# A change to a kernel

A Trainium2 kernel in Tile. Each change is traced through the code before it is run; then its result is given, and at the end why.

## The inputs

From the reference program:

~~~python
D_MODEL = 1024
BATCH = 1
SEQ = 256
DEPTH = 4
N_MIXERS = 3
SB_HEADS = 16
SB_HEAD_DIM = D_MODEL // SB_HEADS
SB_Q_BLOCK = 128
CONV_WIDTH = 3
GLA_HEADS = 4
GLA_DK = D_MODEL // 2
GLA_DV = D_MODEL
GLA_DK_HEAD = GLA_DK // GLA_HEADS
GLA_DV_HEAD = GLA_DV // GLA_HEADS
GLA_GATE_RANK = 16
GLA_GATE_NORMALIZER = 16.0
GLA_CHUNK = 64
D_FF = 4 * D_MODEL
RMS_EPS = 1e-6
kernel_name = "hybrid_sb_conv_gla_sqrelu_sandwich"
_drawn_inputs = setup_inputs
def setup_inputs(seed: int = 0) -> dict:
    key = jax.random.key(seed)
    ks = jax.random.split(key, 16)
    n_sb = (DEPTH + 2) // 3
    n_conv = (DEPTH + 1) // 3
    n_gla = DEPTH // 3
    f32 = jnp.float32
    def nrm(k, shape, scale):
        return jax.random.normal(k, shape, f32) * scale
    d_in_gla = 2 * GLA_DK + 2 * GLA_DV + GLA_GATE_RANK
    return {
        "x": nrm(ks[0], (BATCH, SEQ, D_MODEL), 1.0),
        "norm_gains": 1.0 + nrm(ks[1], (DEPTH, 4, D_MODEL), 0.02),
        "sb_w_qkv": nrm(ks[2], (n_sb, D_MODEL, 3 * D_MODEL), D_MODEL ** -0.5),
        "sb_w_o": nrm(ks[3], (n_sb, D_MODEL, D_MODEL), D_MODEL ** -0.5),
        "conv_w_in": nrm(ks[4], (n_conv, D_MODEL, 3 * D_MODEL), D_MODEL ** -0.5),
        "conv_w": nrm(ks[5], (n_conv, CONV_WIDTH, D_MODEL), CONV_WIDTH ** -0.5),
        "conv_w_out": nrm(ks[6], (n_conv, D_MODEL, D_MODEL), D_MODEL ** -0.5),
        "gla_w_in": nrm(ks[7], (n_gla, D_MODEL, d_in_gla), D_MODEL ** -0.5),
        "gla_w_gate_up": nrm(ks[8], (n_gla, GLA_GATE_RANK, GLA_DK), GLA_GATE_RANK ** -0.5),
        "gla_b_gate": nrm(ks[9], (n_gla, GLA_DK), 0.1),
        "gla_head_norm": 1.0 + nrm(ks[10], (n_gla, GLA_HEADS, GLA_DV_HEAD), 0.02),
        "gla_w_o": nrm(ks[11], (n_gla, GLA_DV, D_MODEL), GLA_DV ** -0.5),
        "ffn_w_up": nrm(ks[12], (DEPTH, D_MODEL, D_FF), D_MODEL ** -0.5),
        "ffn_w_down": nrm(ks[13], (DEPTH, D_FF, D_MODEL), D_FF ** -0.5),
    }
def setup_inputs(seed=0):
    import zlib
    import numpy as np
    out = dict(_drawn_inputs(seed))
    spreads = {}
    factors = {'gla_b_gate': 2.887, 'gla_head_norm': 6.915}
    for name, (base, spread) in spreads.items():
        noise = np.random.default_rng([zlib.crc32(name.encode()), seed]).standard_normal(out[name].shape)
        drawn = base * np.exp(spread * noise) if base else spread * noise
        out[name] = __import__('jax').numpy.asarray(drawn.astype(out[name].dtype))
    for name, factor in factors.items():
        out[name] = (out[name] * factor).astype(out[name].dtype)
    return out
~~~

## The kernel

This version passes the check below.

~~~python
from contextlib import ExitStack
import numpy as np
import concourse.bass as bass
import concourse.tile as tile
from concourse import mybir
from concourse._compat import with_exitstack
F32 = mybir.dt.float32
F32R = mybir.dt.float32r
I32 = mybir.dt.int32
AF = mybir.ActivationFunctionType
ALU = mybir.AluOpType
PSUM = bass.MemoryType.PSUM
P = 128
D = 1024
UNIT = 1024
KT = D // P
SEQ = 256
NT = SEQ // P
DFF = 4096
DEPTH = 4
EPS = 1e-6
NEG = -1.0e30
LEVELS = [64, 32, 16, 8, 4, 2, 1]
HEADS = 4
NP = 8
C_ID, C_TRI, C_MSK, C_A = 0, 128, 256, 512
C_END = C_A + 16 * 128
M_LEV, M_DIAG, M_END = 0, 7 * 64, 7 * 64 + 128
def shape_constants():
    cf = np.zeros((P, C_END), np.float32)
    i = np.arange(P)
    cf[:, C_ID:C_ID + P] = np.eye(P)
    cf[:, C_TRI:C_TRI + P] = np.where(i[:, None] >= i[None, :], -1.0, 0.0)
    cf[:, C_MSK:C_MSK + P] = np.where(i[:, None] >= i[None, :], NEG, 0.0)
    cf[:, C_MSK + P:C_MSK + 2 * P] = cf[:, C_MSK:C_MSK + P]
    ci = np.zeros((P, M_END), np.int32)
    j, t = i[:, None], i[None, :]
    for n, s in enumerate(LEVELS):
        mid = (t // (2 * s)) * (2 * s) + s
        up = (t >= mid) & (j >= mid) & (j <= t)
        low = (t < mid) & (j > t) & (j < mid)
        for c in (C_A, C_A + 8 * P):
            cf[:, c + n * P:c + (n + 1) * P] = (up | low).astype(np.float32)
        uppers = i[(i // s) % 2 == 1]
        same = (i[:, None] // (2 * s)) == (uppers[None, :] // (2 * s))
        lower = ((i // s) % 2 == 0)[:, None]
        ci[:, M_LEV + n * 64:M_LEV + (n + 1) * 64] = (same & lower).astype(np.int32)
    cf[:, C_A + 7 * P:C_A + 8 * P] = (j > t).astype(np.float32)
    cf[:, C_A + 15 * P:C_A + 16 * P] = (j <= t).astype(np.float32)
    ci[:, M_DIAG:M_DIAG + P] = np.eye(P, dtype=np.int32)
    return cf, ci
@with_exitstack
def hybrid_kernel(ctx: ExitStack, tc: tile.TileContext, x, norm_gains, sb_w_qkv, sb_w_o,
                  conv_w_in, conv_w, conv_w_out, gla_w_in, gla_w_gate_up, gla_b_gate,
                  gla_head_norm, gla_w_o, ffn_w_up, ffn_w_down, const_f, const_i, out,
                  phases=None, LA=6, RAW=5, RING=9, SLOTS=20, HP=400, AP=200, EP=200, XP=-40, TP=(400, -80),
                  F1=5.9, F2=1.3, G0=2.0, G1=2.0, LAG=1, PS=2,
                  DEC=([(0, 0), (0, 1), (0, 2), (0, 3), (1, 3), (1, 0)], [(1, 1), (1, 2)])):
    nc = tc.nc
    all_phases = []
    for l in range(DEPTH):
        all_phases += [(("sb", "conv", "gla")[l % 3], l), ("ffn", l)]
    if phases is None:
        phases = all_phases
    def pool(name, bufs, **kw):
        return ctx.enter_context(tc.tile_pool(name=name, bufs=bufs, **kw))
    cp = pool("const", 1)
    rawp = pool("raw", RAW)
    hip = pool("hi", RING)
    lop = pool("lo", RING)
    slots = pool("slots", SLOTS)
    smp = pool("sm", 16)
    accp = pool("accp", 4, space=PSUM)
    cnt = [0]
    def nm(s):
        cnt[0] += 1
        return f"{s}{cnt[0]}"
    def T(pl, shape, dt, tag):
        return pl.tile(shape, dt, tag=tag, name=nm(tag))
    def small(n=1):
        return T(smp, [P, 8], F32, "sm")[:, 0:n]
    def acc_tile():
        return T(accp, [P, 1024], F32, "acc")
    def wk_tile():
        return acc_tile()[:, 0:512]
    def slot(shape=(P, 1024), dt=F32):
        return T(slots, list(shape), dt, "s")
    def scratch():
        return slot()
    def mm(o, l, r, start, stop):
        nc.tensor.matmul(out=o, lhsT=l, rhs=r, start=start, stop=stop, skip_group_check=True)
    nc.scalar.preload_act_table_set("natural_log_exp_and_others")
    h = []
    xv = x.rearrange("b (t p) d -> (b t) p d", p=P)
    for t in range(NT):
        ht = T(cp, [P, D], F32, f"h{t}")
        h.append(ht)
    for cs in (slice(0, 512), slice(512, D)):
        nc.sync.dma_start(out=h[0][:, cs], in_=xv[0][:, cs])
    cfl = T(cp, [P, C_A], F32, "cf")
    nc.scalar.dma_start(out=cfl[:, 0:P], in_=const_f[:, 0:P])
    ident = cfl[:, C_ID:C_ID + P]
    cr = T(cp, [P, C_A], F32R, "cr")
    ident_r, tri_r, msk_r = cr[:, C_ID:C_ID + P], cr[:, C_TRI:C_TRI + P], cr[:, C_MSK:C_MSK + 2 * P]
    mones = T(cp, [P, P], F32, "mones")
    nc.vector.memset(mones, -1.0)
    ones_r = T(cp, [P, P], F32R, "onesr")
    nc.vector.tensor_copy(out=ones_r, in_=mones)
    mhalf = T(cp, [P, 8], F32, "mhalf")
    nc.vector.memset(mhalf, -0.5)
    plan = []
    index = {}
    def add(key, w, k0, n, c0, b):
        a = UNIT // b
        for j in range(n // a):
            index[(key, j)] = len(plan)
            plan.append(((key, j), rows(w, k0 + j * a, a, c0, b), b))
    def rows(w, k0, n, c0, c):
        return w[k0 * P:(k0 + n) * P, c0:c0 + c].rearrange("(a p) c -> p a c", p=P)
    XG = 2
    for kind, l in phases:
        if kind == "ffn":
            for g in range(8):
                if g < XG:
                    if g == 0:
                        for j in range(4):
                            for gg in range(XG):
                                add((l, "up", gg, j), ffn_w_up[l], 2 * j, 2, 512 * gg, 512)
                else:
                    for k in range(2):
                        add((l, "up", g, k), ffn_w_up[l], 0, 8, 512 * g + 256 * k, 256)
                if g >= 2:
                    add((l, "dn", g - 2), ffn_w_down[l], 4 * (g - 2), 4, 0, 1024)
            for g in (6, 7):
                add((l, "dn", g), ffn_w_down[l], 4 * g, 4, 0, 1024)
        elif kind == "sb":
            w = sb_w_qkv[l // 3]
            add((l, "v"), w, 0, 8, 2048, 1024)
            for g in range(4):
                add((l, "q", g), w, 0, 8, 256 * g, 256)
                add((l, "k", g), w, 0, 8, 1024 + 256 * g, 256)
            add((l, "o"), sb_w_o[l // 3], 0, 8, 0, 1024)
        elif kind == "conv":
            w = conv_w_in[0]
            add((l, "b"), w, 0, 8, 0, 1024)
            for g in range(4):
                add((l, "c", g), w, 0, 8, 1024 + 256 * g, 256)
                add((l, "u", g), w, 0, 8, 2048 + 256 * g, 256)
            add((l, "o"), conv_w_out[0], 0, 8, 0, 1024)
        else:
            w = gla_w_in[0]
            add((l, "v"), w, 0, 8, 1024, 1024)
            for i in range(2):
                for g in range(2):
                    add((l, "qk"[i], g), w, 0, 8, 512 * i + 256 * g, 256)
            add((l, "g"), w, 0, 8, 2048, 1024)
            add((l, "o"), gla_w_o[0], 0, 8, 0, 1024)
    ready = {}
    emitted = [0]
    def emit_upto(n):
        while emitted[0] < min(n, len(plan)):
            key, view, b = plan[emitted[0]]
            raw = T(rawp, [P, UNIT], F32, "raw")
            nc.sync.dma_start(out=raw.rearrange("p (a b) -> p a b", b=b), in_=view)
            hi = T(hip, [P, UNIT], F32R, "hi")
            lo = T(lop, [P, UNIT], F32R, "lo")
            for j in range(PS):
                cs = slice(j * UNIT // PS, (j + 1) * UNIT // PS)
                nc.scalar.copy(out=hi[:, cs], in_=raw[:, cs])
                nc.vector.tensor_tensor(out=lo[:, cs], in0=raw[:, cs], in1=hi[:, cs].bitcast(F32), op=ALU.subtract)
            ready[key] = (hi.rearrange("p (a b) -> p a b", b=b), lo.rearrange("p (a b) -> p a b", b=b))
            emitted[0] += 1
    def need(key, j=0):
        emit_upto(index[(key, j)] + 1 + LA)
        return ready[(key, j)]
    gains = {}
    def gain(l, i, eng=None):
        if (l, i) not in gains:
            gt = slot()
            (eng or nc.sync).dma_start(out=gt, in_=norm_gains[l:l + 1, i, :].broadcast_to([P, D]))
            gains[(l, i)] = gt
        return gains[(l, i)]
    def split(hi, lo, src):
        nc.scalar.copy(out=hi, in_=src)
        nc.vector.tensor_tensor(out=lo, in0=src, in1=hi.bitcast(F32), op=ALU.subtract)
    def rstd_of(ss, n=1, more=None):
        r = small(n)
        v = small(n)
        if more is None:
            nc.gpsimd.tensor_scalar(out=v, in0=ss, scalar1=EPS, scalar2=None, op0=ALU.add)
        else:
            nc.gpsimd.tensor_scalar(out=v, in0=ss, scalar1=more, scalar2=EPS, op0=ALU.add, op1=ALU.add)
        nc.gpsimd.tensor_tensor(out=r, in0=v, in1=mhalf[:, 0:n], op=ALU.pow)
        return r
    def sumsq(src):
        ss = small()
        nc.scalar.activation(out=scratch()[:, 0:src.shape[1]], in_=src, func=AF.Square, scale=1.0 / 32.0, accum_out=ss)
        return ss
    def add_norm(accs, l, i, t, dst=None):
        g = gain(l, i)
        ag = scratch()
        ss = []
        c = 0
        for a in accs:
            cs = slice(c, c + a.shape[1])
            c += a.shape[1]
            ss.append(sumsq(a))
            nc.vector.tensor_tensor(out=ag[:, cs], in0=a, in1=g[:, cs], op=ALU.mult)
        r = rstd_of(ss[0], 1, *ss[1:])
        for n, cs in enumerate([slice(0, D)] if dst is None else [slice(0, 512), slice(512, D)]):
            nc.vector.scalar_tensor_tensor(out=h[t][:, cs], in0=ag[:, cs], scalar=r, in1=h[t][:, cs], op0=ALU.mult, op1=ALU.add)
            if dst is not None:
                (nc.sync, nc.scalar)[n].dma_start(out=dst[:, cs], in_=h[t][:, cs])
    xt = T(cp, [P, KT, 2, SEQ], F32R, "xt")
    xth, xtl = xt[:, :, 0, :], xt[:, :, 1, :]
    def transposes(src, dst, n):
        for j in range(n):
            nc.tensor.transpose(out=dst[:, j * P:(j + 1) * P], in_=src[:, j * P:(j + 1) * P], identity=ident)
    def pre_norm(l, i, t, first=False):
        g = gain(l, i)
        xn = scratch()
        if first:
            r = rstd_of(sumsq(h[t][:, 0:512]), 1, sumsq(h[t][:, 512:D]))
        else:
            ss = sumsq(h[t])
            nc.vector.tensor_tensor(out=xn, in0=h[t], in1=g, op=ALU.mult)
            r = rstd_of(ss)
        for half in range(2):
            cs = slice(half * 512, (half + 1) * 512)
            xh = xn[:, cs]
            if first:
                nc.vector.scalar_tensor_tensor(out=xh, in0=h[t][:, cs], scalar=r, in1=g[:, cs], op0=ALU.mult, op1=ALU.mult)
            else:
                nc.vector.tensor_scalar(out=xh, in0=xh, scalar1=r, scalar2=None, op0=ALU.mult)
        return xn
    def turned(xn, t):
        w = acc_tile()
        transposes(xn, w, 8)
        return banks(w)
    def spread(ws, t):
        for half, w in enumerate(ws):
            wv = w.rearrange("p (a b) -> p a b", b=P)
            sl = (slice(None), slice(4 * half, 4 * half + 4), slice(t * P, (t + 1) * P))
            split(xth[sl], xtl[sl], wv)
    def banks(acc):
        return [acc[:, 0:512], acc[:, 512:1024]]
    def x_stat(acc, lh, ll, units, first, last):
        for _ in x_stat_steps(acc, lh, ll, units, first, last):
            pass
    def x_stat_steps(acc, lh, ll, units, first, last):
        nk = len(units)
        for k, ws in enumerate(units):
            st, sp = first and k == 0, last and k == nk - 1
            for n, (wh, wl) in enumerate(ws):
                mm(acc[n], lh[k], wh, st, False)
            for n, (wh, wl) in enumerate(ws):
                mm(acc[n], lh[k], wl, False, False)
            for n, (wh, wl) in enumerate(ws):
                mm(acc[n], ll[k], wh, False, sp)
            yield 0.65 * len(ws)
    def xs(t):
        ts = slice(t * P, (t + 1) * P)
        return [xth[:, k, ts] for k in range(KT)], [xtl[:, k, ts] for k in range(KT)]
    def wide(key, j):
        hi, lo = need(key, j)
        return [(hi[:, 0, n * 512:(n + 1) * 512], lo[:, 0, n * 512:(n + 1) * 512]) for n in range(2)]
    def x_proj_steps(acc, t, key):
        lh, ll = xs(t)
        for j in range(KT):
            yield from x_stat_steps(banks(acc), lh[j:], ll[j:], [wide(key, j)], j == 0, j == KT - 1)
    def x_proj(t, key):
        acc = acc_tile()
        for _ in x_proj_steps(acc, t, key):
            pass
        return acc
    def w_stat_steps(o, key):
        for k in range(KT):
            hi, lo = need(key, k // 4)
            for j in range(2):
                cs = slice(j * P, (j + 1) * P)
                bank = o[:, j * 512:(j + 1) * 512]
                mm(bank, hi[:, k % 4, cs], xt[:, k, :, :].rearrange("p c s -> p (c s)"), k == 0, False)
                mm(bank[:, SEQ:2 * SEQ], lo[:, k % 4, cs], xth[:, k, :], False, k == KT - 1)
            yield 0.69
    def w_stat(o, key):
        for _ in w_stat_steps(o, key):
            pass
    def parts_of(o):
        v = o.rearrange("p (j c s) -> p j c s", j=2, c=2)
        return v[:, :, 0, :], v[:, :, 1, :]
    def pair(ap):
        return ap.rearrange("p (a b) -> p a b", b=SEQ)
    def w_sum(o, out, small_out, scale=None):
        lead, small_ = parts_of(o)
        if scale is None:
            nc.scalar.copy(out=pair(small_out), in_=small_)
            nc.vector.tensor_tensor(out=pair(out), in0=lead, in1=pair(small_out), op=ALU.add)
        else:
            nc.scalar.activation(out=pair(small_out), in_=small_, func=AF.Copy, scale=scale)
            nc.vector.scalar_tensor_tensor(out=pair(out), in0=lead, scalar=scale, in1=pair(small_out),
                                           op0=ALU.mult, op1=ALU.add)
    class Fill:
        def __init__(self, *gens):
            self.gens = list(gens)
        def __call__(self, us=None):
            while self.gens and (us is None or us > 0.15):
                try:
                    us_ = next(self.gens[0])
                    if us is not None:
                        us -= us_
                except StopIteration:
                    self.gens.pop(0)
    def u_pair():
        return slot((P, 4, SEQ), F32R), slot((P, 4, SEQ), F32R)
    def out_proj_steps(l, us, finish):
        for t in range(NT):
            acc = acc_tile()
            ts = slice(t * P, (t + 1) * P)
            for j in range(KT):
                yield from x_stat_steps(banks(acc), [us[j // 4][0][:, j % 4, ts]], [us[j // 4][1][:, j % 4, ts]],
                                        [wide((l, "o"), j)], j == 0, j == KT - 1)
            finish([acc], t)
    def out_proj(l, us, finish):
        Fill(out_proj_steps(l, us, finish))()
    def ffn(l, finish, final=False):
        us = {}
        accs = [None, None]
        parts = {}
        def up_x():
            prs = [u_pair() for _ in range(XG)]
            for g in range(XG):
                us[g] = prs[g]
            for t in range(NT):
                acc = acc_tile()
                lh, ll = xs(t)
                for k in range(4):
                    un = [need((l, "up", g, k)) for g in range(XG)]
                    ws = [[(hi[:, a, :], lo[:, a, :]) for hi, lo in un] for a in range(2)]
                    x_stat(banks(acc), lh[2 * k:], ll[2 * k:], ws, k == 0, k == 3)
                r = scratch()
                nc.scalar.activation(out=r, in_=acc, func=AF.Relu)
                s = scratch()
                nc.vector.tensor_tensor(out=s, in0=r, in1=r, op=ALU.mult)
                w = acc_tile()
                transposes(s, w, 8)
                for g in range(XG):
                    sl = (slice(None), slice(0, 4), slice(t * P, (t + 1) * P))
                    split(us[g][0][sl], us[g][1][sl], banks(w)[g].rearrange("p (a b) -> p a b", b=P))
        def up_w(g):
            us[g] = u_pair()
            for k in range(2):
                w = acc_tile()
                w_stat(w, (l, "up", g, k))
                ys = scratch()
                y, s = ys[:, 0:512], ys[:, 512:1024]
                w_sum(w, y, s)
                nc.vector.scalar_tensor_tensor(out=s, in0=y, scalar=0.0, in1=y, op0=ALU.max, op1=ALU.mult)
                split(us[g][0][:, 2 * k:2 * k + 2, :].rearrange("p a b -> p (a b)"),
                      us[g][1][:, 2 * k:2 * k + 2, :].rearrange("p a b -> p (a b)"), s)
        def down(g, ts_):
            for k in range(4):
                for t in ts_:
                    if accs[t] is None:
                        accs[t] = acc_tile()
                        parts[t] = banks(accs[t])
                        if final and t == NT - 1:
                            parts[t][1] = acc_tile()[:, 0:512]
                    sl = slice(t * P, (t + 1) * P)
                    x_stat(parts[t], [us[g][0][:, k, sl]], [us[g][1][:, k, sl]], [wide((l, "dn", g), k)],
                           g == 0 and k == 0, g == 7 and k == 3)
        up_x()
        for g in range(XG, 8):
            up_w(g)
            if g >= 2:
                down(g - 2, (0, 1))
        for t in range(NT):
            if final and t == NT - 1:
                for n in range(2):
                    for g in (6, 7):
                        for k in range(4):
                            sl = slice(t * P, (t + 1) * P)
                            x_stat(parts[t][n:], [us[g][0][:, k, sl]], [us[g][1][:, k, sl]],
                                   [wide((l, "dn", g), k)[n:n + 1]], False, g == 7 and k == 3)
            else:
                down(6, (t,))
                down(7, (t,))
            finish(parts[t] if final and t == NT - 1 else [accs[t]], t)
    def sb(l, finish):
        qpad = []
        for i in range(4):
            q = slot((P, 2, 2, SEQ), F32R)
            nc.gpsimd.memset(q.bitcast(F32), 0.0)
            qpad.append(q)
        vs = []
        if l == 0:
            accs = [acc_tile() for _ in range(NT)]
            gens = [x_proj_steps(accs[t], t, (l, "v")) for t in range(NT)]
            for j in range(KT + LAG):
                for t in range(NT):
                    if 0 <= j - LAG * t < KT:
                        next(gens[t])
        for t in range(NT):
            acc = accs[t] if l == 0 else x_proj(t, (l, "v"))
            v = slot()
            if t == 0:
                nc.vector.tensor_copy(out=v, in_=acc)
            else:
                nc.scalar.copy(out=v, in_=acc)
            vs.append(v)
        us = [u_pair(), u_pair()]
        def qk_steps(g, res):
            w = acc_tile()
            yield from w_stat_steps(w, (l, "q", g))
            qs = []
            ys = scratch()
            wv = pair(ys[:, 0:512])
            with tc.high_priority(offset=EP):
                w_sum(w, ys[:, 0:512], ys[:, 512:1024])
                for j in range(2):
                    q = qpad[(2 * g + j) % 4]
                    for hd in range(2):
                        rs = slice(64 * hd, 64 * hd + 64)
                        nc.scalar.activation(out=q[rs, 0, hd, :], in_=wv[rs, j, :], func=AF.Copy, scale=0.125)
                        nc.vector.scalar_tensor_tensor(out=q[rs, 1, hd, :], in0=wv[rs, j, :], scalar=0.125,
                                                       in1=q[rs, 0, hd, :].bitcast(F32), op0=ALU.mult, op1=ALU.subtract)
                    qs.append(q)
            w = acc_tile()
            yield from w_stat_steps(w, (l, "k", g))
            k = slot((P, 2, 512), F32R)
            ys = scratch()
            with tc.high_priority(offset=EP):
                w_sum(w, ys[:, 0:512], ys[:, 512:1024])
                split(k[:, 0, :], k[:, 1, :], ys[:, 0:512])
            res[g] = (qs, k)
        def logits(pairs):
            res = []
            for q, k in pairs:
                z = acc_tile()
                z0, z1 = z[:, 0:512], z[:, 512:768]
                z0v = z0.rearrange("p (a b) -> p a b", b=SEQ)
                mm(z0v[:, :, 0:P], ident_r, msk_r.rearrange("p (a b) -> p a b", b=P), True, False)
                mm(z1, ident_r, msk_r, True, False)
                for a, b in ((0, 0), (0, 1), (1, 0)):
                    mm(z0, k[:, a, 0:P], q[:, b, :, :].rearrange("p a b -> p (a b)"), False, False)
                for a, b in ((0, 0), (0, 1), (1, 0)):
                    mm(z1, k[:, a, P:2 * P], q[:, b, :, P:2 * P], False, False)
                res.append((z, scratch()[:, 0:768], scratch()[:, 0:768], slot((P, 768), F32R), slot((P, 768), F32R)))
            for z, a, sp, sh, sl in res:
                nc.scalar.activation(out=a, in_=z[:, 0:768], func=AF.Abs)
            for z, a, sp, sh, sl in res:
                nc.scalar.activation(out=a, in_=a, func=AF.Exp, scale=-1.0)
            for z, a, sp, sh, sl in res:
                nc.scalar.activation(out=a, in_=a, func=AF.Ln, bias=1.0)
                nc.vector.scalar_tensor_tensor(out=sp, in0=z[:, 0:768], scalar=0.0, in1=a, op0=ALU.max, op1=ALU.add)
            for z, a, sp, sh, sl in res:
                nc.scalar.copy(out=sh, in_=sp)
                nc.vector.tensor_tensor(out=sl, in0=sp, in1=sh.bitcast(F32), op=ALU.subtract)
            return [(z, sh, sl) for z, a, sp, sh, sl in res]
        def suffix(zs):
            wts = []
            for z, sh, sl in zs:
                z0, z1 = z[:, 0:512], z[:, 512:768]
                z0v = z0.rearrange("p (a b) -> p a b", b=SEQ)
                for n, s in enumerate((sh, sl)):
                    s1 = s[:, 512:768]
                    mm(z1, tri_r, s1, False, n == 1)
                    mm(z0, tri_r, s[:, 0:512], False, False)
                    mm(z0v[:, :, P:2 * P], ones_r, s1.rearrange("p (a b) -> p a b", b=P), False, n == 1)
                wt = scratch()[:, 0:768]
                nc.scalar.activation(out=wt, in_=z[:, 0:768], func=AF.Exp)
                wts.append((z, wt))
            return wts
        def mixed(pr, zw):
            z, wt = zw
            o = z[:, 768:1024]
            for hd in range(2):
                rows_ = slice(64 * hd, 64 * hd + 64)
                vc = slice(pr * P + 64 * hd, pr * P + 64 * hd + 64)
                mm(o[rows_, 0:SEQ], vs[0][:, vc], wt[:, hd * SEQ:(hd + 1) * SEQ], True, False)
                mm(o[rows_, P:SEQ], vs[1][:, vc], wt[:, 512 + hd * P:512 + (hd + 1) * P], False, True)
            split(us[pr // 4][0][:, pr % 4, :], us[pr // 4][1][:, pr % 4, :], o)
        rest_of_constants()
        qkv = {}
        Fill(qk_steps(0, qkv))()
        proj = out_proj_steps(l, us, finish)
        for g in range(4):
            qs, k = qkv[g]
            fill = Fill(qk_steps(g + 1, qkv)) if g < 3 else Fill(proj)
            with tc.high_priority(offset=AP):
                zs = logits([(qs[0], k[:, :, 0:SEQ]), (qs[1], k[:, :, SEQ:512])])
            fill(F1)
            with tc.high_priority(offset=XP):
                ws = suffix(zs)
            fill(F2)
            with tc.high_priority(offset=AP):
                mixed(2 * g, ws[0])
            fill(None if g < 3 else 0)
            with tc.high_priority(offset=AP):
                mixed(2 * g + 1, ws[1])
        fill()
    def conv(l, finish):
        cw = T(cp, [P, 3, KT], F32, "cw")
        nc.gpsimd.dma_start(out=cw, in_=conv_w[0].rearrange("i (k p) -> p i k", p=P))
        bt = [slot((P, 4, SEQ)) for _ in range(2)]
        bs = []
        for t in range(NT):
            acc = x_proj(t, (l, "b"))
            b = scratch()
            nc.scalar.copy(out=b, in_=acc)
            bs.append(b)
        def turn(t):
            for half in range(2):
                w = wk_tile()
                transposes(bs[t][:, half * 512:], w, 4)
                nc.vector.tensor_copy(out=bt[half][:, :, t * P:(t + 1) * P], in_=w.rearrange("p (a b) -> p a b", b=P))
        turn(0)
        us = [u_pair(), u_pair()]
        for g in range(4):
            w = acc_tile()
            w_stat(w, (l, "c", g))
            cs = scratch()
            c, y = cs[:, 0:512], cs[:, 512:1024]
            w_sum(w, c, y)
            if g == 0:
                turn(1)
            w = acc_tile()
            w_stat(w, (l, "u", g))
            us_ = scratch()
            w_sum(w, us_[:, 0:512], us_[:, 512:1024])
            hp = slot((P, 2, SEQ + 2))
            nc.gpsimd.memset(hp[:, :, 0:2], 0.0)
            nc.vector.tensor_tensor(out=hp[:, :, 2:SEQ + 2], in0=pair(us_[:, 0:512]), in1=pair(c), op=ALU.mult)
            for j in range(2):
                f = 2 * g + j
                yj = y[:, j * SEQ:(j + 1) * SEQ]
                nc.scalar.activation(out=yj, in_=hp[:, j, 0:SEQ], func=AF.Copy, scale=cw[:, 0, f:f + 1])
                for i in (1, 2):
                    nc.vector.scalar_tensor_tensor(out=yj, in0=hp[:, j, i:i + SEQ], scalar=cw[:, i, f:f + 1],
                                                   in1=yj, op0=ALU.mult, op1=ALU.add)
            btv = bt[g // 2][:, 2 * (g % 2):2 * (g % 2) + 2, :].rearrange("p a b -> p (a b)")
            yb = scratch()[:, 0:512]
            nc.vector.tensor_tensor(out=yb, in0=y, in1=btv, op=ALU.mult)
            sl = (slice(None), slice(2 * (g % 2), 2 * (g % 2) + 2), slice(None))
            split(us[g // 2][0][sl].rearrange("p a b -> p (a b)"), us[g // 2][1][sl].rearrange("p a b -> p (a b)"), yb)
        out_proj(l, us, finish)
    def gla(l, finish):
        dma = nc.sync.dma_start
        wg = slot((P, 512))
        nc.gpsimd.memset(wg, 0.0)
        dma(out=wg[0:16, :], in_=gla_w_gate_up[0])
        dma(out=wg[32:33, :], in_=gla_b_gate)
        alr = slot((P, KT, 16))
        dma(out=alr, in_=rows(gla_w_in[0], 0, 8, 3072, 16))
        alw = [slot((P, KT, P), F32R) for _ in range(2)]
        for a in alw:
            nc.gpsimd.memset(a.bitcast(F32), 0.0)
        split(alw[0][:, :, 0:16], alw[1][:, :, 0:16], alr)
        amats = []
        for t in range(NT):
            st = slot((P, 8 * P))
            dma(out=st, in_=const_f[:, C_A + 8 * P * t:C_A + 8 * P * (t + 1)])
            am = slot((P, 8 * P), F32R)
            nc.vector.tensor_copy(out=am, in_=st)
            amats.append(am.rearrange("p (a b) -> p a b", b=P))
        vs = []
        for t in range(NT):
            acc = x_proj(t, (l, "v"))
            v = slot()
            nc.scalar.copy(out=v, in_=acc)
            vs.append(v)
        w = wk_tile()
        for k in range(KT):
            mm(w[:, 0:SEQ], alw[0][:, k, :], xth[:, k, :], k == 0, False)
            mm(w[:, 0:SEQ], alw[0][:, k, :], xtl[:, k, :], False, False)
            mm(w[:, 0:SEQ], alw[1][:, k, :], xth[:, k, :], False, k == KT - 1)
        alT = slot((P, SEQ))
        with tc.high_priority(offset=AP):
            nc.scalar.copy(out=alT, in_=w[:, 0:SEQ])
            nc.gpsimd.memset(alT[32:33, :], 1.0)
        qk4 = [slot((P, HEADS, SEQ)) for _ in range(2)]
        def qk_unit(i, g):
            w = acc_tile()
            yield from w_stat_steps(w, (l, ("q", "k")[i], g))
            o = qk4[i][:, 2 * g:2 * g + 2, :].rearrange("p a b -> p (a b)")
            w_sum(w, o, scratch()[:, 0:512], float(P) ** -0.5 if i == 0 else None)
        Fill(qk_unit(0, 0))()
        ghl = [slot((P, NT, 512), F32R) for _ in range(2)]
        with tc.high_priority(offset=AP):
            w = acc_tile()
            for t in range(NT):
                mm(w[:, t * 512:(t + 1) * 512], alT[:, t * P:(t + 1) * P], wg, True, True)
            a, lg = scratch(), scratch()
            nc.scalar.activation(out=a, in_=w, func=AF.Abs)
            nc.scalar.activation(out=a, in_=a, func=AF.Exp, scale=-1.0)
            nc.scalar.activation(out=a, in_=a, func=AF.Ln, bias=1.0)
            nc.vector.scalar_tensor_tensor(out=lg, in0=w, scalar=0.0, in1=a, op0=ALU.min, op1=ALU.subtract)
            split(*(g.rearrange("p a b -> p (a b)") for g in ghl), lg)
        es = {}
        def decays(t, pr):
            acc = acc_tile()
            av = acc.rearrange("p (h l b) -> p h l b", h=HEADS, l=2)
            for hd in range(HEADS):
                for n in range(2):
                    mm(av[:, hd, :, :], ghl[n][:, t, hd * P:(hd + 1) * P], amats[t][:, 2 * pr:2 * pr + 2, :], n == 0, n == 1)
            e = slot()
            nc.scalar.activation(out=e, in_=acc, func=AF.Exp, scale=1.0 / 16.0)
            es[(t, pr)] = e.rearrange("p (h l b) -> p h l b", h=HEADS, l=2)
        fill = Fill(qk_unit(0, 1), qk_unit(1, 0), qk_unit(1, 1))
        fill(5.2)
        for t, pr in DEC[0]:
            decays(t, pr)
            fill(1.4)
        fill()
        cif = slot((P, M_END), I32)
        dma(out=cif, in_=const_i)
        hn = slot()
        dma(out=hn, in_=gla_head_norm.rearrange("a h d -> a (h d)").broadcast_to([P, D]))
        q4, k4 = qk4
        def diagonal(t):
            ts = slice(t * P, (t + 1) * P)
            pt = slot((P, HEADS, P))
            nc.gpsimd.memset(pt, 0.0)
            w = wk_tile()
            for hd in range(HEADS):
                mm(w[:, hd * P:(hd + 1) * P], k4[:, hd, ts], q4[:, hd, ts], True, True)
            dm = cif[:, M_DIAG:M_DIAG + P].rearrange("p (a b) -> p a b", a=1).broadcast_to([P, HEADS, P])
            nc.vector.copy_predicated(out=pt, mask=dm, data=w.rearrange("p (a b) -> p a b", b=P))
            return pt
        def weigh(t, pr):
            ts = slice(t * P, (t + 1) * P)
            ev = es[(t, pr)]
            for lv in range(2):
                n = 2 * pr + lv
                e = ev[:, :, lv, :]
                if n == 7:
                    nc.vector.tensor_tensor(out=e, in0=e, in1=(k4, q4)[t][:, :, ts], op=ALU.mult)
                else:
                    s = LEVELS[n]
                    for half, src in ((0, k4), (1, q4)):
                        def vw(ap):
                            return ap.rearrange("p h (b x s) -> p h b x s", x=2, s=s)[:, :, :, half, :]
                        nc.vector.tensor_tensor(out=vw(e), in0=vw(e), in1=vw(src[:, :, ts]), op=ALU.mult)
        def level_scores(t, pr, pt):
            ev = es[(t, pr)]
            sw = wk_tile()
            for lv in range(2):
                n = 2 * pr + lv
                if n == 7:
                    continue
                s = LEVELS[n]
                so = sw[:, lv * 256:(lv + 1) * 256].rearrange("p (h c) -> p h c", h=HEADS)
                for hd in range(HEADS):
                    mu = ev[:, hd, lv, :].rearrange("p (b x s) -> p b x s", x=2, s=s)[:, :, 1, :]
                    mm(so[:, hd, :], ev[:, hd, lv, :], mu, True, True)
                po = pt.rearrange("p h (b x s) -> p h b x s", x=2, s=s)[:, :, :, 1, :]
                ms = cif[:, M_LEV + 64 * n:M_LEV + 64 * (n + 1)].rearrange("p (a b s) -> p a b s", a=1, s=s)
                ms = ms.broadcast_to([P, HEADS, 64 // s, s])
                nc.vector.copy_predicated(out=po, mask=ms, data=so.rearrange("p h (b s) -> p h b s", s=s))
        def gate_steps(t, res):
            acc = acc_tile()
            yield from x_proj_steps(acc, t, (l, "g"))
            a = scratch()
            nc.scalar.activation(out=a, in_=acc, func=AF.Abs)
            nc.scalar.activation(out=a, in_=a, func=AF.Exp, scale=-1.0)
            nc.scalar.activation(out=a, in_=a, func=AF.Ln, bias=1.0)
            nc.vector.scalar_tensor_tensor(out=a, in0=acc, scalar=0.0, in1=a, op0=ALU.min, op1=ALU.subtract)
            nc.scalar.activation(out=a, in_=a, func=AF.Exp)
            gg = slot()
            nc.vector.tensor_tensor(out=gg, in0=acc, in1=a, op=ALU.mult)
            nc.gpsimd.tensor_tensor(out=gg, in0=gg, in1=hn, op=ALU.mult)
            res[t] = gg
        def mix(t, parts, gg, us):
            acc = acc_tile()
            for hd in range(HEADS):
                o = acc[:, hd * 256:(hd + 1) * 256]
                for n, (pt, v) in enumerate(parts):
                    mm(o, pt[:, hd, :], v[:, hd * 256:(hd + 1) * 256], n == 0, n == len(parts) - 1)
            ss = small(HEADS)
            jk = scratch()
            for hd in range(HEADS):
                cs = slice(hd * 256, (hd + 1) * 256)
                nc.scalar.activation(out=jk[:, cs], in_=acc[:, cs], func=AF.Square, scale=1.0 / 16.0, accum_out=ss[:, hd:hd + 1])
            og = scratch()
            nc.vector.tensor_tensor(out=og, in0=acc, in1=gg, op=ALU.mult)
            r = rstd_of(ss, HEADS)
            for half in range(2):
                for hd in (2 * half, 2 * half + 1):
                    cs = slice(hd * 256, (hd + 1) * 256)
                    nc.vector.tensor_scalar(out=og[:, cs], in0=og[:, cs], scalar1=r[:, hd:hd + 1], scalar2=None, op0=ALU.mult)
                w = wk_tile()
                transposes(og[:, half * 512:], w, 4)
                sl = (slice(None), slice(0, 4), slice(t * P, (t + 1) * P))
                split(us[half][0][sl], us[half][1][sl], w.rearrange("p (a b) -> p a b", b=P))
        gates = {}
        fill = Fill(gate_steps(0, gates))
        for pr in range(4):
            weigh(0, pr)
        p0 = diagonal(0)
        fill(G0)
        for pr in range(4):
            with tc.high_priority(offset=AP):
                level_scores(0, pr, p0)
            fill(G0)
            if pr < len(DEC[1]):
                decays(*DEC[1][pr])
        fill()
        fill = Fill(gate_steps(1, gates))
        for pr in (3, 0, 1, 2):
            weigh(1, pr)
        us = [u_pair(), u_pair()]
        p1 = diagonal(1)
        fill(G1)
        with tc.high_priority(offset=AP):
            mix(0, [(p0, vs[0])], gates[0], us)
        w = wk_tile()
        for hd in range(HEADS):
            mm(w[:, hd * P:(hd + 1) * P], es[(0, 3)][:, hd, 1, :], es[(1, 3)][:, hd, 1, :], True, True)
        px = slot((P, HEADS, P))
        nc.scalar.copy(out=px.rearrange("p a b -> p (a b)"), in_=w)
        for pr in (3, 0, 1, 2):
            with tc.high_priority(offset=AP):
                level_scores(1, pr, p1)
            fill(G1)
        fill()
        with tc.high_priority(offset=AP):
            mix(1, [(px, vs[0]), (p1, vs[1])], gates[1], us)
        out_proj(l, us, finish)
    pre = {"ffn": 2}
    k, l = phases[0]
    gain(l, pre.get(k, 0), nc.sync)
    with tc.manual_schedule(engines={mybir.EngineType.DVE, mybir.EngineType.Activation}):
        first = (l, pre.get(k, 0))
        ws = turned(pre_norm(*first, 0, True), 0)
        emit_upto(1)
        spread(ws, 0)
        nc.sync.dma_start(out=h[1], in_=xv[1])
        ws = turned(pre_norm(*first, 1), 1)
        emit_upto(2)
        spread(ws, 1)
        emit_upto(3)
        emit_upto(LA)
    rest = [True]
    def rest_of_constants():
        if rest:
            rest.pop()
            nc.gpsimd.dma_start(out=cfl[:, P:C_A], in_=const_f[:, P:C_A])
            nc.vector.tensor_copy(out=cr, in_=cfl)
    outv = out.rearrange("b (t p) d -> (b t) p d", p=P)
    for n, (kind, l) in enumerate(phases):
        nxt = phases[n + 1] if n + 1 < len(phases) else None
        def finish(acc, t, kind=kind, l=l, nxt=nxt):
            with tc.high_priority(offset=HP):
                add_norm(acc, l, 3 if kind == "ffn" else 1, t, None if nxt else outv[t])
                if nxt:
                    xn = pre_norm(nxt[1], pre.get(nxt[0], 0), t)
            if nxt:
                with tc.high_priority(offset=TP[t]):
                    ws = turned(xn, t)
                with tc.high_priority(offset=HP):
                    spread(ws, t)
        if kind == "ffn":
            ffn(l, finish, nxt is None)
        else:
            {"sb": sb, "conv": conv, "gla": gla}[kind](l, finish)
_INS = ["x", "norm_gains", "sb_w_qkv", "sb_w_o", "conv_w_in", "conv_w", "conv_w_out", "gla_w_in",
        "gla_w_gate_up", "gla_b_gate", "gla_head_norm", "gla_w_o", "ffn_w_up", "ffn_w_down"]
_OUTS = [((1, 256, 1024), "float32")]
def kernel(**inputs):
    import concourse.bacc as _bacc
    from concourse.bass_utils import run_bass_kernel_spmd as _run
    nc = _bacc.Bacc("TRN2", target_bir_lowering=False, num_devices=1)
    inputs = dict(inputs)
    inputs["const_f"], inputs["const_i"] = shape_constants()
    arrays, args = {}, []
    for name in _INS + ["const_f", "const_i"]:
        a = np.ascontiguousarray(inputs[name])
        arrays[f"in_{name}_dram"] = a
        args.append(nc.dram_tensor(f"in_{name}_dram", a.shape, mybir.dt.from_np(a.dtype), kind="ExternalInput").ap())
    for i, (shape, dtype) in enumerate(_OUTS):
        dt = mybir.dt.from_np(np.dtype(dtype))
        args.append(nc.dram_tensor(f"out_{i}_dram", shape, dt, kind="ExternalOutput").ap())
    with tile.TileContext(nc) as tc:
        hybrid_kernel(tc, *args)
    r = _run(nc, [arrays], core_ids=[0])
    got = tuple(r.results[0][f"out_{i}_dram"] for i in range(len(_OUTS)))
    return got[0]
~~~

## The check

Each version is built for the chip and then run in the instruction-level simulator with its race detector on. The run must end, and the outputs must be finite and agree with the reference within bounds. A version can fail by a data race, a semaphore race, a deadlock, NaN or inf, wrong values, a read of memory that it has not written, or a refusal by the build. The simulator fills memory that was never written with NaN and refuses most reads of bytes that still belong to an earlier tile. Tile gives a tile its slot at its first write; tiles of one tag take their slots in the order in which the code first writes them, while other ready work may be reordered; a deadlock over slots is found when the kernel is built.

## Change 1, to the kernel above

~~~diff
--- before.py
+++ after.py
@@ -70,7 +70,8 @@
     lop = pool("lo", RING)
     slots = pool("slots", SLOTS)
     smp = pool("sm", 16)
-    accp = pool("accp", 4, space=PSUM)
+    accp = pool("accp", 2, space=PSUM)
+    unitp = pool("unitp", 2, space=PSUM)
     cnt = [0]
     def nm(s):
         cnt[0] += 1
@@ -82,7 +83,9 @@
     def acc_tile():
         return T(accp, [P, 1024], F32, "acc")
     def wk_tile():
-        return acc_tile()[:, 0:512]
+        return unit_tile()[:, 0:512]
+    def unit_tile():
+        return T(unitp, [P, 1024], F32, "unit")
     def slot(shape=(P, 1024), dt=F32):
         return T(slots, list(shape), dt, "s")
     def scratch():
@@ -234,7 +237,7 @@
                 nc.vector.tensor_scalar(out=xh, in0=xh, scalar1=r, scalar2=None, op0=ALU.mult)
         return xn
     def turned(xn, t):
-        w = acc_tile()
+        w = unit_tile()
         transposes(xn, w, 8)
         return banks(w)
     def spread(ws, t):
@@ -312,9 +315,9 @@
                     self.gens.pop(0)
     def u_pair():
         return slot((P, 4, SEQ), F32R), slot((P, 4, SEQ), F32R)
-    def out_proj_steps(l, us, finish):
+    def out_proj_steps(l, us, finish, first=acc_tile):
         for t in range(NT):
-            acc = acc_tile()
+            acc = first() if t == 0 else acc_tile()
             ts = slice(t * P, (t + 1) * P)
             for j in range(KT):
                 yield from x_stat_steps(banks(acc), [us[j // 4][0][:, j % 4, ts]], [us[j // 4][1][:, j % 4, ts]],
@@ -341,7 +344,7 @@
                 nc.scalar.activation(out=r, in_=acc, func=AF.Relu)
                 s = scratch()
                 nc.vector.tensor_tensor(out=s, in0=r, in1=r, op=ALU.mult)
-                w = acc_tile()
+                w = unit_tile()
                 transposes(s, w, 8)
                 for g in range(XG):
                     sl = (slice(None), slice(0, 4), slice(t * P, (t + 1) * P))
@@ -349,7 +352,7 @@
         def up_w(g):
             us[g] = u_pair()
             for k in range(2):
-                w = acc_tile()
+                w = unit_tile()
                 w_stat(w, (l, "up", g, k))
                 ys = scratch()
                 y, s = ys[:, 0:512], ys[:, 512:1024]
@@ -363,8 +366,6 @@
                     if accs[t] is None:
                         accs[t] = acc_tile()
                         parts[t] = banks(accs[t])
-                        if final and t == NT - 1:
-                            parts[t][1] = acc_tile()[:, 0:512]
                     sl = slice(t * P, (t + 1) * P)
                     x_stat(parts[t], [us[g][0][:, k, sl]], [us[g][1][:, k, sl]], [wide((l, "dn", g), k)],
                            g == 0 and k == 0, g == 7 and k == 3)
@@ -409,7 +410,7 @@
             vs.append(v)
         us = [u_pair(), u_pair()]
         def qk_steps(g, res):
-            w = acc_tile()
+            w = unit_tile()
             yield from w_stat_steps(w, (l, "q", g))
             qs = []
             ys = scratch()
@@ -424,7 +425,7 @@
                         nc.vector.scalar_tensor_tensor(out=q[rs, 1, hd, :], in0=wv[rs, j, :], scalar=0.125,
                                                        in1=q[rs, 0, hd, :].bitcast(F32), op0=ALU.mult, op1=ALU.subtract)
                     qs.append(q)
-            w = acc_tile()
+            w = unit_tile()
             yield from w_stat_steps(w, (l, "k", g))
             k = slot((P, 2, 512), F32R)
             ys = scratch()
@@ -482,7 +483,7 @@
         rest_of_constants()
         qkv = {}
         Fill(qk_steps(0, qkv))()
-        proj = out_proj_steps(l, us, finish)
+        proj = out_proj_steps(l, us, finish, unit_tile)
         for g in range(4):
             qs, k = qkv[g]
             fill = Fill(qk_steps(g + 1, qkv)) if g < 3 else Fill(proj)
@@ -516,14 +517,14 @@
         turn(0)
         us = [u_pair(), u_pair()]
         for g in range(4):
-            w = acc_tile()
+            w = unit_tile()
             w_stat(w, (l, "c", g))
             cs = scratch()
             c, y = cs[:, 0:512], cs[:, 512:1024]
             w_sum(w, c, y)
             if g == 0:
                 turn(1)
-            w = acc_tile()
+            w = unit_tile()
             w_stat(w, (l, "u", g))
             us_ = scratch()
             w_sum(w, us_[:, 0:512], us_[:, 512:1024])
@@ -579,7 +580,7 @@
             nc.gpsimd.memset(alT[32:33, :], 1.0)
         qk4 = [slot((P, HEADS, SEQ)) for _ in range(2)]
         def qk_unit(i, g):
-            w = acc_tile()
+            w = unit_tile()
             yield from w_stat_steps(w, (l, ("q", "k")[i], g))
             o = qk4[i][:, 2 * g:2 * g + 2, :].rearrange("p a b -> p (a b)")
             w_sum(w, o, scratch()[:, 0:512], float(P) ** -0.5 if i == 0 else None)
~~~

### Trace

1. The diff, hunk by hunk.
 - Pools: `accp` goes from 4 to 2 buffers, and a new PSUM pool `unitp` with 2 buffers is added.
 - Helpers: `wk_tile` now slices a new `unit_tile`, of shape [P, 1024] F32 and tag "unit".
 - `turned`: its transpose target becomes a unit tile.
 - `out_proj_steps`: new parameter `first=acc_tile`, used for t == 0 only.
 - `up_x`: the transpose target becomes a unit tile.
 - `up_w`: the projection target becomes a unit tile.
 - `down`: the separate second half of the last accumulator (`parts[t][1] = acc_tile()[:, 0:512]`) is removed.
 - `qk_steps`: both targets become unit tiles.
 - `sb`: `proj` is built with `unit_tile`.
 - `conv`: the c and u targets become unit tiles.
 - `gla`: the `qk_unit` target becomes a unit tile.

2. PSUM space and names. A [P, 1024] F32 tile is 4096 bytes per partition, which is two 2 KiB banks. Two acc and two unit tiles make 4 × 4096 = 16384 bytes, exactly the 16 KiB that the Trainium skill's PSUM page gives per partition. `wk_tile` calls `unit_tile` before its `def`, but only at call time, when the closure is bound. The default `first=acc_tile` is evaluated after `acc_tile` exists, and the parameter shadows the outer `first` tuple harmlessly. Space and names close.

3. The test for a slot deadlock. Each tag is first written in code order, so the question is whether any point of that order needs more than two live tiles of one tag.

4. Start. `ws = turned(pre_norm(*first, 0, True), 0)` takes unit 1, read by `spread(ws, 0)`. The second `turned` takes unit 2, read by `spread(ws, 1)`. At most one is live at a time in code order, and no acc tile is involved.

5. `sb`, values. For l == 0 `accs` holds two acc tiles. With LAG = 1, j = 0 starts t = 0 alone, j = 1..7 runs both, and j = 8 finishes t = 1. Two are live, which fits. Each is then copied into v and released. For l == 3 `x_proj` makes one at a time.

6. `sb`, heads. `qk_steps` takes one unit for q, consumed by `w_sum`, then one for k. `logits` takes two acc tiles z, held through `suffix` and `mixed`, because `o = z[:, 768:1024]`. For g = 0, 1 and 2 the fill is `qk_steps(g + 1)`, which now takes unit tiles only. So acc live is 2 and unit live is 1. The next `logits` comes after both `mixed` calls.

7. `sb`, g = 3: does the output projection ask for a third acc tile while both z are live? Its t = 0 tile is `first()`, a unit. F1 = 5.9 runs steps costing 1.3: 4.6, 3.3, 2.0, 0.7, -0.6, which is j = 0..4. F2 = 1.3 runs j = 5. These read us for head pairs 0..5, all written by `mixed` in g = 0..2. Then `fill(None if g < 3 else 0)` does nothing, since 0 is not above 0.15. `mixed(7, ...)` precedes the last `fill()`, which runs j = 6 and 7, `finish` for t = 0, and only then `acc_tile()` for t = 1. Both z have had their last read by that point. This closes the most exposed place.

8. The `finish` inside that generator. `add_norm` reads the unit accumulator for the last time, then `turned` takes a unit. One more is free even before release. For t = 1, acc is read, then a unit is taken. Live unit count stays at 2 or less.

9. `ffn`. `up_x` takes one acc per t, read by Relu, and then one unit for the transposes, read by `split`. `up_w` takes one unit per k, ended by `w_sum`. At g = 2 `down(0, (0, 1))` takes accs[0] and accs[1], which stay live until `finish`. Between those points g = 3..7 use only units, and `finish` for t = 0 uses a unit in `turned`. Does anything take a third acc tile? The removed line was the one that would have done so in the final phase, and it is gone.

10. Final phase with the removed line. `parts[1]` is now both banks of accs[1]. In g = 0, k = 0, each bank gets its own start matmul. The tail loop passes `parts[t][n:]` with one weight pair, `wide(...)[n:n + 1]`, so n = 0 writes bank 0 and n = 1 writes bank 1, each stopping at g == 7, k == 3. `finish(parts[t])` gives `add_norm` two 512-column views, the widths as before. By the skill's zero region rule a start clears only its own bank, so the two groups do not touch each other's bits. Values hold.

11. `conv`. `x_proj` holds one acc at a time. `turn(0)` uses two wk units in sequence, each read by its copy. At g == 0 the c unit has been summed before `turn(1)`, and the u unit follows. `out_proj` uses the default, so acc for both t, with the first read by `add_norm` before the second begins.

12. `gla`, front part. v uses acc singly, and the low-rank `w` is a unit read by the alT copy. The gate logits use one acc, read by Abs and the min/subtract. `decays` takes one acc, read by Exp at once, while `qk_unit` holds one unit. Limits hold.

13. `gla`, mixers. `gate_steps(0)` holds one acc across several fills. In between, `decays(*DEC[1][pr])` takes a second acc for pr = 0 and again for pr = 1, each ended by its Exp before the next. Live count peaks at 2. `diagonal` and `level_scores` use units, one at a time. `gate_steps(1)` is open when `mix(0, ...)` takes acc: again 2, and mix releases it through the Square and `og` reads. Its transposes use units. `fill()` ends gate 1 before `mix(1, ...)`. It closes with no slack.

14. Data dependence on a shared tile: does any held accumulator share a bank with another live tile? Every tile is 4096 bytes, a whole two banks, so acc and unit tiles never share one. Engine legality is unchanged: writers are matmuls and transposes, readers are ScalarE and VectorE, and no GpSimd operand lies in PSUM (`gg` and `hn` are slots).

15. Weighing. Every point of code order needs at most two acc and two unit tiles, so executing in code order always frees a slot, and the "s", hi and lo rings keep their order and counts. The riskiest new access is the first write of `proj`'s t = 0 tile while both z are live; `acc = first() if t == 0 else acc_tile()` puts it in a unit, and the t = 1 tile comes after `mixed(2 * g + 1, ws[1])`. The peaks of 2 in `gla` leave no margin but fit. The forecast is a pass, with a leftover chance that the scheduler's priorities jam the tighter pools.

Verdict before the run: it passes the check (chance of passing: 88 in 100).

### Result

The version passed the check.

## Why change 1 passed

A near version deadlocked:

~~~text
DeadlockException: Deadlock detected!
Tile acc1673_9610 (needed by I-9612, InstMatmult from kernel.py::94) is waiting for a slot of tag 'acc' of pool 'accp' (bufs=2); all of that tag's slots are held by acc1668_9594, acc1672_9609.
Tile hi1711_9851 (needed by I-9853, InstTensorCopy from kernel.py::172) is waiting for a slot of tag 'hi' of pool 'hi' (bufs=9); all of that tag's slots are held by hi1638_9373, hi1641_9381, hi1654_9487, hi1657_9511, hi1678_9639, hi1681_9659, hi1687_9682, hi1690_9706, hi1708_9831.
[cut]
~~~

From that version to this one:

~~~diff
--- before.py
+++ after.py
@@ -367,6 +367,4 @@
                         accs[t] = acc_tile()
                         parts[t] = banks(accs[t])
-                        if final and t == NT - 1:
-                            parts[t][1] = acc_tile()[:, 0:512]
                     sl = slice(t * P, (t + 1) * P)
                     x_stat(parts[t], [us[g][0][:, k, sl]], [us[g][1][:, k, sl]], [wide((l, "dn", g), k)],
~~~

With `accp` at two buffers, the place that could most easily break is the final `ffn`. `down` takes `accs[0]` and `accs[1]` at its first call and holds both until each `finish`, so a third first write of tag acc in that stretch can never get a slot if both `finish` calls wait, directly or through the hi ring, on work behind it.

The near version made exactly that write: `parts[t][1] = acc_tile()[:, 0:512]` under `if final and t == NT - 1`. Its message has an InstMatmult's tile acc1673_9610 waiting while acc1668_9594 and acc1672_9609 hold both slots. The message names tiles, not roles, but the names carry the counter of `nm`: 1672 and 1673 are adjacent, as the two `acc_tile()` calls for t = 1 are, and 1668 fits t = 0's tile, with the three names of one weight unit (raw, hi, lo) between. So the holders are `accs[0]` and `accs[1]`, and the waiter is the second half of the last accumulator. The hi ring entry likely follows from the stalled matmuls. The holders cannot be released: `accs[1]` is last read by `finish` for t = 1 and `accs[0]` by `finish` for t = 0, and both need later `dn` units that cannot enter the hi ring while the blocked matmuls have yet to read the earlier ones.

Without those two lines, `parts[t] = banks(accs[t])` keeps both halves in one two-bank tile, and the stretch needs two acc tiles. Elsewhere the peak is also two: in the first and last mixers, `acc = first() if t == 0 else acc_tile()` puts the output projection's first tile in a unit while both z are live. The deciding rule, that first writes of a tag follow code order, is Tile's as the check states it; the message shows the two holders.

On a chip. No chip run of this version is shown, and a pass in the simulator leaves that open.

The trace in hindsight. The forecast was right. Step 9 decided it: it named the removed line as the one that "would have done so in the final phase", a third acc tile, which the near version's deadlock confirms; step 7 closes the other tight place. Recounted: 4 × 4096 = 16384 bytes; the fills of 5.9 and 1.3 at 1.3 a step give j = 0..4 and j = 5; `gate_steps` with `decays` or `mix` peaks at two acc. The pass settles the doubt left in step 15, that scheduler priorities might jam the tighter pools.

To carry over. When a change cuts a PSUM pool's buffers, count the live tiles of that tag along code order, above all where two accumulators stay open across a long loop, and check that no conditional branch there first-writes one more.
